# Reordering the first half-width feed-forward products around the late mix statistics in the output-projection tail

A Trainium2 kernel in Tile, reviewed for correctness before it was run.

## The reference

~~~python
import jax, jax.numpy as jnp
from jax import lax
import numpy as np
D_MODEL = 1024
BATCH = 1
SEQ = 512
DEPTH = 1
CHUNK = 64
PLE_DIM = 256
EPS = 1e-6
D_SGU = 1024
SGU_BLOCK = 128
SGU_HEADS = 8
SGU_HEAD_DIM = D_SGU // SGU_HEADS
D_CONV = 1024
CONV_WIDTH = 31
D_POOL = 1024
POOL_WINDOWS = (2, 4, 8, 16)
POOL_GROUPS = len(POOL_WINDOWS)
POOL_GROUP_DIM = D_POOL // POOL_GROUPS
N_BRANCH = 3
D_IN = 2 * D_SGU + 2 * D_CONV + D_POOL + N_BRANCH * D_MODEL
SPLITS = (2 * D_SGU, 2 * D_SGU + 2 * D_CONV, 2 * D_SGU + 2 * D_CONV + D_POOL)
D_FF = -(-8 * D_MODEL // (3 * 256)) * 256
kernel_name = "hybrid_sgu_conformer_pool_block"
def rms_norm(x, g):
    xf = x.astype(jnp.float32)
    y = xf * lax.rsqrt(jnp.mean(xf * xf, axis=-1, keepdims=True) + EPS)
    return (y * g.astype(jnp.float32)).astype(x.dtype)
def layer_norm(x, g, b):
    xf = x.astype(jnp.float32)
    mu = jnp.mean(xf, axis=-1, keepdims=True)
    xc = xf - mu
    var = jnp.mean(xc * xc, axis=-1, keepdims=True)
    y = xc * lax.rsqrt(var + EPS) * g.astype(jnp.float32) + b.astype(jnp.float32)
    return y.astype(x.dtype)
def sgu_mask():
    c = jnp.arange(SGU_BLOCK) // CHUNK
    return c[None, :] <= c[:, None]
def spatial_gating(z, w_s, b_s, g_v, b_v):
    u, v = jnp.split(z, 2, axis=-1)
    v = layer_norm(v, g_v, b_v)
    bsz, s, _ = v.shape
    nb = s // SGU_BLOCK
    v = v.reshape(bsz, nb, SGU_BLOCK, SGU_HEADS, SGU_HEAD_DIM)
    w = jnp.where(sgu_mask()[None], w_s, jnp.zeros_like(w_s))
    mixed = jnp.einsum('hij,bnjhc->bnihc', w, v) + b_s.T[None, None, :, :, None]
    return u * mixed.reshape(bsz, s, D_SGU)
def conformer_conv(z, w_dw, b_dw, g_ln, b_ln):
    a, gate = jnp.split(z, 2, axis=-1)
    h = a * jax.nn.sigmoid(gate)
    h = lax.conv_general_dilated(
        h, w_dw, window_strides=(1,), padding=((CONV_WIDTH - 1, 0),),
        dimension_numbers=('NWC', 'WIO', 'NWC'),
        feature_group_count=D_CONV) + b_dw
    h = layer_norm(h, g_ln, b_ln)
    return jax.nn.silu(h)
def multiscale_pool(z, w_pool, s_pool):
    bsz, s, _ = z.shape
    zf = z.astype(jnp.float32)
    cs = jnp.cumsum(zf, axis=1)
    t = jnp.arange(1, s + 1, dtype=jnp.float32)
    outs = []
    for gi, w in enumerate(POOL_WINDOWS):
        sl = slice(gi * POOL_GROUP_DIM, (gi + 1) * POOL_GROUP_DIM)
        c = cs[..., sl]
        prev = jnp.pad(c[:, :s - w], ((0, 0), (w, 0), (0, 0)))
        cnt = jnp.minimum(t, float(w))[None, :, None]
        outs.append((c - prev) / cnt - zf[..., sl])
    pooled = jnp.stack(outs, axis=2).astype(z.dtype)
    mixed = jnp.einsum('bsgc,gcd->bsgd', pooled, w_pool)
    return mixed.reshape(bsz, s, D_POOL) * s_pool
def setup_inputs(seed: int = 0) -> dict:
    key = jax.random.key(seed)
    ks = jax.random.split(key, 32)
    f32 = jnp.float32
    def nrm(k, shape, scale):
        return jax.random.normal(k, shape, f32) * scale
    def gain(k, shape):
        return 1.0 + 0.05 * jax.random.normal(k, shape, f32)
    L = DEPTH
    return {
        "x": nrm(ks[0], (BATCH, SEQ, D_MODEL), 1.0),
        "p": nrm(ks[1], (DEPTH, BATCH, SEQ, PLE_DIM), 1.0),
        "g_mix_pre": gain(ks[2], (L, D_MODEL)),
        "w_in": nrm(ks[3], (L, D_MODEL, D_IN), D_MODEL ** -0.5),
        "w_sgu_s": nrm(ks[4], (L, SGU_HEADS, SGU_BLOCK, SGU_BLOCK), SGU_BLOCK ** -0.5),
        "b_sgu_s": 1.0 + 0.1 * jax.random.normal(ks[5], (L, SGU_HEADS, SGU_BLOCK), f32),
        "g_sgu_v": gain(ks[6], (L, D_SGU)),
        "b_sgu_v": nrm(ks[7], (L, D_SGU), 0.02),
        "w_sgu_out": nrm(ks[8], (L, D_SGU, D_MODEL), D_SGU ** -0.5),
        "w_dw": nrm(ks[9], (L, CONV_WIDTH, 1, D_CONV), CONV_WIDTH ** -0.5),
        "b_dw": nrm(ks[10], (L, D_CONV), 0.02),
        "g_conv_ln": gain(ks[11], (L, D_CONV)),
        "b_conv_ln": nrm(ks[12], (L, D_CONV), 0.02),
        "w_conv_out": nrm(ks[13], (L, D_CONV, D_MODEL), D_CONV ** -0.5),
        "w_pool": nrm(ks[14], (L, POOL_GROUPS, POOL_GROUP_DIM, POOL_GROUP_DIM), POOL_GROUP_DIM ** -0.5),
        "s_pool": 1.0 + 0.1 * jax.random.normal(ks[15], (L, D_POOL), f32),
        "w_pool_out": nrm(ks[16], (L, D_POOL, D_MODEL), D_POOL ** -0.5),
        "w_out": nrm(ks[17], (L, D_MODEL, D_MODEL), D_MODEL ** -0.5),
        "g_mix_post": gain(ks[18], (L, D_MODEL)),
        "g_ffn_pre": gain(ks[19], (L, D_MODEL)),
        "w_ffn_in": nrm(ks[20], (L, D_MODEL, 2 * D_FF), D_MODEL ** -0.5),
        "w_ffn_out": nrm(ks[21], (L, D_FF, D_MODEL), D_FF ** -0.5),
        "g_ffn_post": gain(ks[22], (L, D_MODEL)),
        "w_ple": nrm(ks[23], (L, PLE_DIM, D_MODEL), PLE_DIM ** -0.5),
        "w_ple_gate": nrm(ks[24], (L, D_MODEL, D_MODEL), D_MODEL ** -0.5),
    }
def reference(x, p, g_mix_pre, w_in, w_sgu_s, b_sgu_s, g_sgu_v, b_sgu_v, w_sgu_out,
              w_dw, b_dw, g_conv_ln, b_conv_ln, w_conv_out, w_pool, s_pool, w_pool_out,
              w_out, g_mix_post, g_ffn_pre, w_ffn_in, w_ffn_out, g_ffn_post,
              w_ple, w_ple_gate):
    h = x
    bsz, s, _ = x.shape
    for i in range(DEPTH):
        hn = rms_norm(h, g_mix_pre[i])
        proj = hn @ w_in[i]
        z_sgu, z_conv, z_pool, z_gate = jnp.split(proj, SPLITS, axis=-1)
        br_a = spatial_gating(jax.nn.gelu(z_sgu), w_sgu_s[i], b_sgu_s[i],
                              g_sgu_v[i], b_sgu_v[i]) @ w_sgu_out[i]
        br_b = conformer_conv(z_conv, w_dw[i], b_dw[i],
                              g_conv_ln[i], b_conv_ln[i]) @ w_conv_out[i]
        br_c = multiscale_pool(z_pool, w_pool[i], s_pool[i]) @ w_pool_out[i]
        gates = jax.nn.sigmoid(z_gate).reshape(bsz, s, N_BRANCH, D_MODEL)
        merged = gates[:, :, 0] * br_a + gates[:, :, 1] * br_b + gates[:, :, 2] * br_c
        h = h + rms_norm(merged @ w_out[i], g_mix_post[i])
        hn = rms_norm(h, g_ffn_pre[i])
        f_gate, f_up = jnp.split(hn @ w_ffn_in[i], 2, axis=-1)
        f = (jax.nn.silu(f_gate) * f_up) @ w_ffn_out[i]
        h = h + rms_norm(f, g_ffn_post[i])
        h = h + jax.nn.sigmoid(h @ w_ple_gate[i]) * (p[i] @ w_ple[i])
    return h
_drawn_inputs = setup_inputs
def setup_inputs(seed=0):
    import zlib
    import numpy as np
    out = dict(_drawn_inputs(seed))
    spreads = {}
    factors = {'g_sgu_v': 3.367, 'b_sgu_v': 8.0, 'b_dw': 3.926, 'g_conv_ln': 2.706, 'b_conv_ln': 8.0}
    for name, (base, spread) in spreads.items():
        noise = np.random.default_rng([zlib.crc32(name.encode()), seed]).standard_normal(out[name].shape)
        drawn = base * np.exp(spread * noise) if base else spread * noise
        out[name] = __import__('jax').numpy.asarray(drawn.astype(out[name].dtype))
    for name, factor in factors.items():
        out[name] = (out[name] * factor).astype(out[name].dtype)
    return out
~~~

## The kernel before

This version read memory that it had not written, or went out of bounds:

~~~text
RuntimeError: Attempt to read data for sbuf tensor o_inv_4193 (id: 533) accessed memory that's potentially conflicting with
  - o_sq_3996 (line 93, id: 503)
~~~

~~~python
from contextlib import ExitStack, contextmanager
import concourse.bass as bass
import concourse.tile as tile
from concourse import mybir
from concourse._compat import with_exitstack
F32 = mybir.dt.float32
F32R = mybir.dt.float32r
BF16 = mybir.dt.bfloat16
I32 = mybir.dt.int32
AF = mybir.ActivationFunctionType
ALU = mybir.AluOpType
PSUM = bass.MemoryType.PSUM
P = 128
T = 512
H = 256
D = 1024
KT = D // P
NB = T // P
Q = 32
NQ = P // Q
WIDTH = 31
DFF = 2816
FT = DFF // P
EPS = 1e-6
WINDOWS = (2, 4, 8, 16)
GROUPS = (0, 1, 2, 3)
RSQRT_SEED = 1597404670.0
RSQRT_C1, RSQRT_C2, RSQRT_S = 1.50821101, 0.50740908, 0.375 ** 0.2
HALVES = (slice(0, H), slice(H, T))
FULL = slice(0, T)
VECS = (
    "g_mix_pre", "b_dw", "g_conv_ln", "b_conv_ln", "s_pool",
    "g_mix_post", "g_ffn_pre", "g_ffn_post", "b_sgu_s",
)
N_VEC = len(VECS) * KT
N_RAW = 3
N_FIRST = 2 * N_RAW * P
N_WARM = 8
TAPS = (4, 4, 5, 2, 5)
TAPS_U = 4
X_AHEAD = (1, 2, 4, 8, 8, 8, 8, 8)
DMA_K = 5
STAT_K, STAT_A, STAT_H = 3, 18, 7
K_HALF = 3
MIX_CUT = ((0,), (1,))
MIX_SUM = (0, 1)
PLE_STAT = 2
PLE_CUT = {4: (0,), 5: (1,), 6: (2, 3, 4, 5, 6, 7)}
class InOrder:
    def __init__(self, tc):
        self.tc, self.on = tc, False
    def engine(self, engine):
        order = self
        class Engine:
            def __getattr__(self, name):
                op = getattr(engine, name)
                def call(*args, **kw):
                    inst = op(*args, **kw)
                    return order.tc.keep_in_program_order(inst) if order.on else inst
                return call
        return Engine()
    @contextmanager
    def __call__(self, on=True):
        was, self.on = self.on, on
        yield
        self.on = was
@with_exitstack
def hybrid_block(
    ctx: ExitStack,
    tc: tile.TileContext,
    xT, pT, vecs, gb_v, w_first, w_sgu, w_mix, w_pool, w_ffn_in, w_ffn_out, w_ple, w_ple_gate, out,
):
    nc = tc.nc
    order = InOrder(tc)
    dve, act_e = order.engine(nc.vector), order.engine(nc.scalar)
    pe_order = InOrder(tc)
    pe = pe_order.engine(order.engine(nc.tensor))
    dram = ctx.enter_context(tc.tile_pool(name="dram", bufs=KT, space=bass.MemoryType.DRAM))
    const = ctx.enter_context(tc.tile_pool(name="const", bufs=1))
    stream = ctx.enter_context(tc.tile_pool(name="stream", bufs=3))
    wide = ctx.enter_context(tc.tile_pool(name="wide", bufs=2))
    act = ctx.enter_context(tc.tile_pool(name="act", bufs=8))
    tmp = ctx.enter_context(tc.tile_pool(name="tmp", bufs=6))
    stat = ctx.enter_context(tc.tile_pool(name="stat", bufs=2))
    psum = ctx.enter_context(tc.tile_pool(name="psum", bufs=7, space=PSUM))
    def bank(name):
        return psum.tile([P, T], F32, tag="ps", name=name)
    def wide_tile(name):
        return wide.tile([P, KT, T], F32, tag="wide", name=name)
    def slot(tag, name, dt=F32R, shape=(2, T)):
        return act.tile([P, *shape], dt, tag=tag, name=name, bufs=6 if tag == "tm" else 8)
    def t2(name, n=T):
        return tmp.tile([P, n], F32, tag="t2", name=name)
    def row(name):
        return stat.tile([P, T], F32, tag="row", name=name)
    vec = const.tile([P, N_VEC + WIDTH * KT], F32, name="vec")
    x_all = wide_tile("x_all")
    first_all = wide.tile([P, KT * T], F32, tag="wide", name="first_all")
    first_raw = []
    def first_cuts(k):
        return ((0, 2 * P), (2 * P, N_FIRST)) if k == 0 else ((0, N_FIRST),)
    nc.scalar.dma_start(out=vec[:, :N_VEC], in_=vecs[:, :N_VEC])
    x_ahead = 0
    for k in range(KT):
        if k < 5:
            first_raw.append(first_all[:, k * N_FIRST:(k + 1) * N_FIRST])
        else:
            first_raw.append(slot("hn", "first_raw", F32, (D,))[:, :N_FIRST])
        while x_ahead < X_AHEAD[k]:
            nc.sync.dma_start(out=x_all[:, x_ahead], in_=xT[:, x_ahead])
            x_ahead += 1
        for c0, c1 in first_cuts(k):
            nc.sync.dma_start(out=first_raw[k][:, c0:c1], in_=w_first[k][:, c0:c1])
    def col(name, k):
        i = VECS.index(name) * KT + k
        return vec[:, i:i + 1]
    def tap(k, j):
        i = N_VEC + k * WIDTH + j
        return vec[:, i:i + 1]
    mean_mat = const.tile([P, P], F32R, name="mean_mat")
    dve.memset(mean_mat.bitcast(F32), 1.0 / D)
    warm = const.tile([P, 1], F32, name="warm")
    act_e.copy(warm, mean_mat.bitcast(F32)[:, :1])
    warm_up = const.tile([P, T], BF16, name="warm_up")
    dve.memset(warm_up, 0.0)
    ps = psum.tile([P, T], F32, tag="pst", name="ps_warm", bufs=1)
    for n in N_WARM * (T,) + (H,):
        pe.matmul(ps[:, :n], lhsT=warm_up[:, :P], rhs=warm_up[:, :n], start=True, stop=True)
    cnt_i = const.tile([P, WINDOWS[-1]], I32, name="cnt_i")
    nc.gpsimd.iota(cnt_i, pattern=[[1, WINDOWS[-1]]], base=1, channel_multiplier=0)
    rcnt = const.tile([P, WINDOWS[-1]], F32, name="rcnt")
    dve.tensor_copy(rcnt, cnt_i)
    dve.reciprocal(rcnt, rcnt)
    def split(hi, lo, src):
        act_e.copy(hi, src)
        dve.tensor_tensor(out=lo, in0=src, in1=hi, op=ALU.subtract)
    def split_scaled(hi, lo, src, scale):
        act_e.activation(out=hi, in_=src, func=AF.Copy, scale=scale)
        dve.scalar_tensor_tensor(out=lo, in0=src, scalar=scale, in1=hi,
                                       op0=ALU.mult, op1=ALU.subtract)
    def split_dma(hi, lo, src):
        act_e.copy(hi, src)
        act_e.activation(out=lo, in_=src, func=AF.Copy, scale=-1.0)
        nc.gpsimd.dma_start(out=lo, in_=src, accum_op=ALU.add)
    class Weights:
        AHEAD = 2
        def __init__(self):
            self.todo, self.ready, self.split = [], [], split_dma
        def add(self, src, tag=None):
            self.todo.append((src, tag))
        def _next(self):
            src, tag = self.todo.pop(0)
            n = src.shape[1]
            raw = stream.tile([P, D], F32, tag="raw", name="raw")
            nc.sync.dma_start(out=raw[:, :n], in_=src)
            if tag is None:
                hi = stream.tile([P, D], F32R, tag="hi", name="hi")
                lo = stream.tile([P, D], F32R, tag="lo", name="lo")
            else:
                hi = slot(tag, "w_hi", shape=(D,))
                lo = slot(tag, "w_lo", shape=(D,))
            self.split(hi[:, :n], lo[:, :n], raw[:, :n])
            self.ready.append((hi, lo))
        def ahead(self, n):
            while self.todo and len(self.ready) < n:
                self._next()
        def get(self, ahead=AHEAD):
            self.ahead(1)
            got = self.ready.pop(0)
            self.ahead(ahead)
            return got
    weights = Weights()
    def mm3(out, wh, wl, xh, xl, first, last):
        pe.matmul(out, lhsT=wh, rhs=xh, start=first, stop=False)
        pe.matmul(out, lhsT=wh, rhs=xl, start=False, stop=False)
        pe.matmul(out, lhsT=wl, rhs=xh, start=False, stop=last)
    def blk(w, k):
        return w[:, k * P:(k + 1) * P]
    def product(ps, w, acts, hs=FULL, k0=0, last=True, between=None):
        hi, lo = w
        for i, a in enumerate(acts):
            if between and 2 * i == len(acts):
                between()
            mm3(ps[:, hs], blk(hi, i), blk(lo, i), a[:, 0, hs], a[:, 1, hs],
                k0 + i == 0, last and i == len(acts) - 1)
    def product_k_outer(banks, blocks, acts, hs, ks=range(KT), started=False, between=None):
        done = 0
        for k in ks:
            for w, x in ((0, 0), (1, 0), (0, 1)):
                for ps, block in zip(banks, blocks):
                    if between:
                        between(done)
                    done += 1
                    pe.matmul(ps[:, hs], lhsT=blk(block[w], k), rhs=acts[k][:, x, hs],
                              start=k == w == x == 0 and not started,
                              stop=k == len(acts) - 1 and x == 1)
    background = []
    def drain(n):
        for _ in range(min(n, len(background))):
            with order():
                background.pop(0)()
    def rsqrt(y, a, t):
        dve.tensor_scalar(out=y.bitcast(I32), in0=a.bitcast(I32), scalar1=-0.5,
                          scalar2=RSQRT_SEED, op0=ALU.mult, op1=ALU.add)
        dve.tensor_tensor(out=t, in0=y, in1=y, op=ALU.mult)
        dve.scalar_tensor_tensor(out=t, in0=t, scalar=-RSQRT_C2 * RSQRT_S, in1=a,
                                 op0=ALU.mult, op1=ALU.mult)
        dve.scalar_tensor_tensor(out=y, in0=t, scalar=RSQRT_C1 * RSQRT_S, in1=y,
                                 op0=ALU.add, op1=ALU.mult)
        third_order(y, a, t)
    def table_rsqrt(y, a, t):
        table_guess(y, a)
        third_order(y, a, t)
    def table_guess(y, a):
        act_e.activation(out=y, in_=a, func=AF.Abs_reciprocal_sqrt, scale=RSQRT_S ** -2)
    def load_table(func):
        act_e.activation(out=warm, in_=mean_mat.bitcast(F32)[:, :1], func=func)
    def third_order(y, a, t):
        dve.tensor_tensor(out=t, in0=y, in1=y, op=ALU.mult)
        dve.tensor_tensor(out=t, in0=t, in1=a, op=ALU.mult)
        dve.scalar_tensor_tensor(out=t, in0=t, scalar=-10.0 / 3.0 * RSQRT_S ** 2, in1=t,
                                 op0=ALU.add, op1=ALU.mult)
        dve.scalar_tensor_tensor(out=y, in0=t, scalar=5.0 * RSQRT_S ** 4, in1=y,
                                 op0=ALU.add, op1=ALU.mult)
    def channel_mean(sums, halves=None):
        ps = psum.tile([P, T], F32, tag="pst", name="ps_stat", bufs=1)
        ps = ps[:, :sums.shape[1]]
        if halves is None:
            pe.matmul(ps, lhsT=mean_mat.bitcast(F32), rhs=sums, start=True, stop=True)
        else:
            for i, half in enumerate(halves):
                pe.matmul(ps, lhsT=mean_mat, rhs=half, start=i == 0, stop=i == 1)
        return ps
    def split_sums(sums):
        n = sums.shape[1]
        if n == T:
            halves = [tmp.tile([P, T], F32R, tag="t2", name="sum_half") for _ in range(2)]
        else:
            both = tmp.tile([P, 2, n], F32R, tag="t2", name="sum_half")
            halves = [both[:, i] for i in range(2)]
        split(*halves, sums)
        return halves
    def inv_rms(sums, y, halves=None, rsqrt=rsqrt):
        rsqrt(y, channel_mean(sums, halves), t2("rs_t", sums.shape[1]))
    def square(src, name="sq"):
        sq = t2(name, src.shape[1])
        act_e.activation(out=sq, in_=src, func=AF.Square)
        return sq
    def add_square(sums, src, i, engine):
        if i == 0:
            act_e.activation(out=sums, in_=src, func=AF.Square)
        else:
            add_sq(sums, square(src), i, engine)
    def add_sq(sums, sq, i, engine):
        if i == 1:
            dve.scalar_tensor_tensor(out=sums, in0=sq, scalar=EPS * D / P, in1=sums,
                                     op0=ALU.add, op1=ALU.add)
        else:
            engine.tensor_tensor(out=sums, in0=sums, in1=sq, op=ALU.add)
    C_U, C_V, C_A, C_G, C_P, C_M = 0, 8, 16, 24, 32, 40
    S_SGU, S_CONV, S_POOL, S_OUT = 64, 72, 80, 88
    N_HALF = 2
    N_PAIR = 3
    def add_mix(*blocks):
        for b in blocks:
            weights.add(w_mix[b])
    for k in range(N_RAW, KT):
        add_mix(C_A + k, C_G + k)
    add_mix(*range(C_V, C_V + 8))
    weights.add(w_sgu, "tm")
    add_mix(*range(C_U, C_U + 8))
    SGU_LAG = 6
    for n in range(KT + SGU_LAG):
        if n < KT:
            add_mix(C_M + n)
        if n >= SGU_LAG:
            add_mix(S_SGU + n - SGU_LAG)
    for g in GROUPS:
        add_mix(C_P + 2 * g, C_P + 2 * g + 1)
        if 0 < g < GROUPS[-1]:
            weights.add(w_pool[g - 1])
    POOL_LAG = 3
    for n in range(KT + POOL_LAG):
        if n < KT:
            add_mix(C_M + 16 + n)
        if n == 0:
            weights.add(w_pool[GROUPS[-2]])
        if n == POOL_LAG:
            weights.add(w_pool[GROUPS[-1]])
        if n >= POOL_LAG:
            add_mix(S_POOL + n - POOL_LAG)
    add_mix(*range(C_M + 8, C_M + 16))
    add_mix(*range(S_CONV, S_CONV + KT))
    for n in range(KT):
        weights.add(w_mix[S_OUT + n], "tm" if KT - N_HALF <= n < KT - 1 else None)
    for b in range(2 * FT):
        weights.add(w_ffn_in[b], "br" if b < 4 else "tm" if 6 <= b < 9 else None)
    ffn_out_cuts = ((0, 8), (8, 15), (15, 22))
    N_LAST = 3
    def add_out(n, c):
        c0, c1 = ffn_out_cuts[c]
        weights.add(w_ffn_out[n][:, c0 * P:c1 * P])
    for n in range(KT - 2):
        for c in range(3):
            add_out(n, c)
    for n, c in ((KT - 2, 0), (KT - 1, 0), (KT - 2, 1), (KT - 2, 2)):
        add_out(n, c)
    weights.add(pT, "hn")
    weights.add(w_ple[0], "hn")
    add_out(KT - 1, 1)
    add_out(KT - 1, 2)
    weights.add(w_ple[1], "hn")
    for n in range(KT):
        weights.add(w_ple_gate[n], "hn" if n == 0 else None)
    xg = [slot("br", f"xg{k}") for k in range(KT)]
    x_sums = row("x_sums")
    first = []
    for k in range(KT):
        if k < 7:
            pair = [slot("cv" if k < 4 else "tm", "first", shape=(D,)) for _ in range(2)]
        else:
            pair = [stream.tile([P, D], F32R, tag=t, name=t) for t in ("hi", "lo")]
        first.append([w[:, :N_FIRST] for w in pair])
    def x_high(k):
        act_e.activation(out=xg[k][:, 0], in_=x_all[:, k], func=AF.Copy, scale=col("g_mix_pre", k))
    def x_low(k):
        dve.scalar_tensor_tensor(out=xg[k][:, 1], in0=x_all[:, k], scalar=col("g_mix_pre", k),
                                 in1=xg[k][:, 0], op0=ALU.mult, op1=ALU.subtract)
    def w_split(k):
        for c0, c1 in first_cuts(k):
            hi, lo = (w[:, c0:c1] for w in first[k])
            (split_dma if k >= DMA_K else split)(hi, lo, first_raw[k][:, c0:c1])
    def x_square(k):
        add_square(x_sums, x_all[:, k], k, dve)
    h_conv = [slot("cv", f"h_conv{i}", F32) for i in range(4)]
    acc = [slot("cv", f"acc{i}", F32) for i in range(4)]
    def h_of(k):
        return h_conv[k // 2][:, k % 2, :]
    def acc_of(k):
        return acc[k // 2][:, k % 2, :]
    def conv_first(k):
        dve.tensor_scalar(out=acc_of(k), in0=h_of(k), scalar1=tap(k, WIDTH - 1),
                                    scalar2=col("b_dw", k), op0=ALU.mult, op1=ALU.add)
    def conv_tap(k, s):
        dve.scalar_tensor_tensor(
            out=acc_of(k)[:, s:], in0=h_of(k)[:, :T - s], scalar=tap(k, WIDTH - 1 - s),
            in1=acc_of(k)[:, s:], op0=ALU.mult, op1=ALU.add)
    def conv_add(k):
        if k == 1:
            nc.gpsimd.tensor_tensor(out=conv_sum, in0=acc_of(0), in1=acc_of(1), op=ALU.add)
        elif k > 1:
            nc.gpsimd.tensor_tensor(out=conv_sum, in0=conv_sum, in1=acc_of(k), op=ALU.add)
    def queue_conv(k):
        background.append(lambda: conv_first(k))
        for s in range(1, WIDTH):
            background.append(lambda s=s: conv_tap(k, s))
        background.append(lambda: conv_add(k))
    def glu(k, ps_a, ps_g, scale=None):
        sig = t2("sig")
        src = ps_g
        if scale is not None:
            dve.tensor_tensor(out=sig, in0=ps_g, in1=scale, op=ALU.mult)
            src = sig
        act_e.activation(out=sig, in_=src, func=AF.Sigmoid)
        if scale is not None:
            dve.tensor_tensor(out=sig, in0=sig, in1=scale, op=ALU.mult)
        dve.tensor_tensor(out=h_of(k), in0=ps_a, in1=sig, op=ALU.mult)
        queue_conv(k)
    hn = [slot("hn", f"hn{k}") for k in range(KT)]
    x_inv = row("x_inv")
    conv_sum = row("conv_sum")
    banks = [bank("ps_first") for _ in range(2 * N_RAW)]
    def first_product(k, passes, js=range(2 * N_RAW)):
        for w, a in passes:
            for j in js:
                pe.matmul(banks[j], lhsT=blk(first[k][w], j), rhs=xg[k][:, a],
                          start=k == 0 and w == a == 0, stop=k == KT - 1 and w == 1)
    passes = ((0, 0), (0, 1), (1, 0))
    with order():
        (c0, c1), cut = first_cuts(0)
        hi, lo = (w[:, c0:c1] for w in first[0])
        dve.tensor_copy(hi, first_raw[0][:, c0:c1])
        x_high(0)
        dve.tensor_tensor(out=lo, in0=first_raw[0][:, c0:c1], in1=hi, op=ALU.subtract)
        x_low(0)
        hi, lo = (w[:, slice(*cut)] for w in first[0])
        split(hi, lo, first_raw[0][:, slice(*cut)])
        first_product(0, passes, range(c1 // P))
        first_product(0, passes, range(c1 // P, 2 * N_RAW))
        x_square(0)
        x_high(1)
        w_split(1)
        x_low(1)
        x_square(1)
        x_square(2)
        first_product(1, passes)
        x_high(2)
        w_split(2)
        x_low(2)
        for k in range(3, 6):
            x_square(k)
        first_product(2, passes)
        x_high(3)
        w_split(3)
        for k in range(6, KT):
            x_square(k)
        x_low(3)
        for k in (4, 5):
            x_high(k)
            w_split(k)
            if k == 4:
                x_halves = split_sums(x_sums)
            x_low(k)
        first_product(3, passes[:2])
        ps_x = channel_mean(x_sums, x_halves)
        first_product(3, passes[2:])
        for k in range(4, KT):
            if k >= 6:
                x_high(k)
                w_split(k)
        weights.ahead(2)
        weights.split = split
        rsqrt(x_inv, ps_x, t2("rs_t"))
        x_low(6)
        x_low(7)
        low = None
        for i in range(KT):
            t = t2("nrm")
            dve.scalar_tensor_tensor(out=t, in0=x_all[:, i], scalar=col("g_mix_pre", i),
                                     in1=x_inv, op0=ALU.mult, op1=ALU.mult)
            act_e.copy(hn[i][:, 0], t)
            if low:
                low()
            low = lambda i=i, t=t: dve.tensor_tensor(out=hn[i][:, 1], in0=t, in1=hn[i][:, 0],
                                                     op=ALU.subtract)
        low()
        for k in range(4, KT):
            first_product(k, passes)
    nc.sync.dma_start(out=vec[:, N_VEC:], in_=vecs[:, N_VEC:])
    for k in range(N_RAW):
        glu(k, banks[2 * k], banks[2 * k + 1], x_inv)
    for k in range(N_RAW, KT):
        pair = []
        for _ in range(2):
            ps = bank("ps_ag")
            w = weights.get()
            with order():
                product(ps, w, hn)
            pair.append(ps)
            drain(TAPS[0])
        glu(k, *pair)
    def natural(dst, evacuate, taps):
        for c in range(2):
            banks = [bank("ps_nat") for _ in range(NB)]
            for kk in range(4):
                hi, lo = weights.get()
                for b in range(NB):
                    if b == NB // 2:
                        yield c, kk, 0
                    ts = slice(b * P, (b + 1) * P)
                    for j in range(2):
                        k = 2 * kk + j
                        a = hn[k]
                        ws = slice(j * T, (j + 1) * T)
                        pe.matmul(banks[b], lhsT=a[:, 0, ts], rhs=hi[:, ws],
                                         start=k == 0, stop=False)
                        pe.matmul(banks[b], lhsT=a[:, 1, ts], rhs=hi[:, ws],
                                         start=False, stop=False)
                        pe.matmul(banks[b], lhsT=a[:, 0, ts], rhs=lo[:, ws],
                                         start=False, stop=k == KT - 1)
                drain(taps)
                if kk == 3:
                    for b in range(NB):
                        evacuate(dst, b, c, banks[b])
                yield c, kk, 1
    def blocks_of(t):
        return t.rearrange("p a b -> p (a b)").rearrange("p (g n a) -> p n g a", n=NB, a=Q)
    def of_head(t, h):
        return t[:, h]
    def grouped(t):
        return t.rearrange("p (g a) -> p g a", a=Q)
    v_tile = wide_tile("v_all")
    v_all = blocks_of(v_tile)
    v_stats = const.tile([P, NB, 2, 6], F32, name="v_stats")
    def v_gelu(dst, b, c, ps):
        v = dst[:, b, c * T // Q:(c + 1) * T // Q]
        act_e.activation(out=v, in_=grouped(ps), func=AF.Gelu_apprx_tanh)
        dve.bn_stats(out=v_stats[:, b, c, :], in_=v)
    g_bc = slot("tm", "g_bc", F32, (D,))
    nc.sync.dma_start(out=g_bc, in_=gb_v[0:1, :].broadcast_to([P, D]))
    b_bc = slot("tm", "b_bc", F32, (D,))
    nc.sync.dma_start(out=b_bc, in_=gb_v[1:2, :].broadcast_to([P, D]))
    for _ in natural(v_all, v_gelu, TAPS[1]):
        pass
    mv = const.tile([P, NB, 2], F32, name="v_mv")
    for b in range(NB):
        dve.bn_aggr(out=mv[:, b, :], in_=v_stats[:, b])
    v_a = const.tile([P, NB], F32, name="v_a")
    v_y = const.tile([P, NB], F32, name="v_y")
    v_t = const.tile([P, NB], F32, name="v_t")
    dve.tensor_scalar(out=v_a, in0=mv[:, :, 1], scalar1=EPS, scalar2=None, op0=ALU.add)
    rsqrt(v_y, v_a, v_t)
    def v_norm(b):
        dve.tensor_scalar(out=v_all[:, b], in0=v_all[:, b], scalar1=mv[:, b, 0:1],
                                scalar2=v_y[:, b:b + 1], op0=ALU.subtract, op1=ALU.mult)
    def v_gain(b):
        dve.tensor_tensor(out=v_all[:, b], in0=v_all[:, b], in1=grouped(g_bc), op=ALU.mult)
        nc.gpsimd.tensor_tensor(out=v_all[:, b], in0=v_all[:, b], in1=grouped(b_bc), op=ALU.add)
    background[:0] = [lambda f=f, b=b: f(b) for b in range(NB) for f in (v_norm, v_gain)]
    sg_hi, sg_lo = weights.get()
    for w in (sg_hi, sg_lo):
        masked = w.rearrange("p (h i) -> p h i", h=KT)
        dve.memset(masked[64:128, :, 0:64].bitcast(F32), 0.0)
    u_tile = wide_tile("u_all")
    u_all = blocks_of(u_tile)
    def u_gelu(dst, b, c, ps):
        act_e.activation(out=dst[:, b, c * T // Q:(c + 1) * T // Q], in_=grouped(ps),
                         func=AF.Gelu_apprx_tanh)
    sgu_T = [None] * KT
    def mix_head(h):
        cs = slice(h * P, (h + 1) * P)
        vs = slot("tm", "v_split")
        split(vs[:, 0], vs[:, 1], of_head(v_tile, h))
        ps = bank("ps_mix")
        mm3(ps, sg_hi[:, cs], sg_lo[:, cs], vs[:, 0], vs[:, 1], True, True)
        gated, corners = t2("gated"), t2("corners")
        sgu_T[h] = slot("br", f"sgu{h}")
        with order():
            dve.scalar_tensor_tensor(out=gated, in0=ps, scalar=col("b_sgu_s", h),
                                     in1=of_head(u_tile, h), op0=ALU.add, op1=ALU.mult)
            dve.transpose(out=corners, in_=gated)
        home = dram.tile([P, T], F32, name="home")
        for i in range(NQ):
            nc.sync.dma_start(
                out=home[:, i * P:(i + 1) * P].rearrange("(q a) f -> a q f", q=NQ),
                in_=corners[i * Q:(i + 1) * Q].rearrange("a (q f) -> a q f", q=NQ))
        nc.sync.dma_start(out=sgu_T[h][:, 1].bitcast(F32), in_=home)
    def split_head(h):
        hi, lo = sgu_T[h][:, 0], sgu_T[h][:, 1]
        with order():
            act_e.copy(hi, lo.bitcast(F32))
        dve.tensor_tensor(out=lo, in0=lo.bitcast(F32), in1=hi, op=ALU.subtract)
    heads = {(1, 0): ((), (0,)), (1, 1): ((), (1,)), (2, 1): ((), (2,)),
             (3, 0): ((0,), ()), (3, 1): ((1,), (3,))}
    for c, kk, behind in natural(u_all, u_gelu, 0):
        pe_order.on = c == 1 or kk == 3
        done, mixed = heads.get((kk, behind), ((), ())) if c == 1 else ((), ())
        for h in done:
            split_head(h)
        for h in mixed:
            mix_head(h)
        if behind:
            drain(TAPS_U)
    pe_order.on = False
    merged = wide_tile("merged")
    def gate_tile(dst, taps, between=None):
        ps = bank("ps_gate")
        w = weights.get()
        half = KT // 2 if between else KT
        product(ps, w, hn[:half], last=not between)
        if between:
            between()
            product(ps, [h[:, half * P:] for h in w], hn[half:], k0=half)
        act_e.activation(out=dst, in_=ps, func=AF.Sigmoid)
        drain(taps)
    def branch_tile(acts, taps):
        ps = bank("ps_br")
        product(ps, weights.get(), acts)
        drain(taps)
        return ps
    for n in range(KT + SGU_LAG):
        if n < KT:
            gate_tile(merged[:, n, :], TAPS[2])
        if n < SGU_LAG:
            for h in ((), (2,), (3,), (4,), (5, 6), (7,))[n]:
                split_head(h)
            for h in ((4,), (5, 6), (7,), (), (), ())[n]:
                mix_head(h)
        else:
            i = n - SGU_LAG
            ps = branch_tile(sgu_T, TAPS[2])
            gate = merged[:, i, :].rearrange("p (n i b) -> p i n b", n=NB, i=NQ)
            dve.tensor_tensor(out=gate, in0=ps.rearrange("p (i n b) -> p i n b", n=NB, i=NQ),
                              in1=gate, op=ALU.mult)
    z_all = wide_tile("z_all")
    pool_T = [None] * KT
    pooled = [None] * 4
    def pool_windows(gi):
        w = WINDOWS[gi]
        z = z_all[:, 2 * gi:2 * gi + 2, :]
        cur, d = z, 1
        while d < w:
            nxt = slot("tm", "win", F32)
            nc.gpsimd.tensor_tensor(out=nxt[:, :, d:], in0=cur[:, :, d:], in1=cur[:, :, :T - d], op=ALU.add)
            nc.gpsimd.tensor_copy(nxt[:, :, :d], cur[:, :, :d])
            cur, d = nxt, 2 * d
        head = rcnt[:, None, :w].broadcast_to([P, 2, w])
        dve.tensor_tensor(out=cur[:, :, :w], in0=cur[:, :, :w], in1=head, op=ALU.mult)
        dve.tensor_tensor(out=cur[:, :, :w], in0=cur[:, :, :w], in1=z[:, :, :w], op=ALU.subtract)
        dve.scalar_tensor_tensor(out=cur[:, :, w:], in0=cur[:, :, w:], scalar=1.0 / w,
                                       in1=z[:, :, w:], op0=ALU.mult, op1=ALU.subtract)
        hi = slot("tm", "pl_hi")
        lo = slot("tm", "pl_lo")
        split(hi, lo, cur)
        pooled[gi] = hi, lo
    def pool_map(gi):
        wh, wl = weights.get()
        hi, lo = pooled[gi]
        for j in range(2):
            n = 2 * gi + j
            ps = bank("ps_pool")
            for k in range(2):
                s = slice(k * 256 + j * P, k * 256 + (j + 1) * P)
                mm3(ps, wh[:, s], wl[:, s], hi[:, k], lo[:, k], k == 0, k == 1)
            pool_T[n] = slot("br", f"pool{n}")
            split_scaled(pool_T[n][:, 0], pool_T[n][:, 1], ps, col("s_pool", n))
    for g in GROUPS:
        for n in (2 * g, 2 * g + 1):
            ps = bank("ps_z")
            product(ps, weights.get(), hn)
            act_e.copy(z_all[:, n, :], ps)
            drain(TAPS[3])
        pool_windows(g)
        if 0 < g < GROUPS[-1]:
            pool_map(g - 1)
    gates = []
    maps = {0: lambda: pool_map(GROUPS[-2]), POOL_LAG: lambda: pool_map(GROUPS[-1])}
    for n in range(KT + POOL_LAG):
        if n < KT:
            gates.append(t2("gate"))
            gate_tile(gates[n], TAPS[4], maps.get(n))
        if n == KT + POOL_LAG - 1:
            drain(len(background))
            conv_halves = split_sums(conv_sum)
        if n >= POOL_LAG:
            i = n - POOL_LAG
            ps = branch_tile(pool_T, TAPS[4])
            t = t2("br")
            dve.tensor_tensor(out=t, in0=ps, in1=gates[i], op=ALU.mult)
            nc.gpsimd.tensor_tensor(out=merged[:, i, :], in0=merged[:, i, :], in1=t, op=ALU.add)
    ps_mu = channel_mean(conv_sum, conv_halves)
    var_sum = row("var_sum")
    conv_inv = row("conv_inv")
    conv_T = [slot("br", f"conv{k}") for k in range(KT)]
    def ln_center(k):
        dve.tensor_tensor(out=acc_of(k), in0=acc_of(k), in1=ps_mu, op=ALU.subtract)
        add_square(var_sum, acc_of(k), k, dve)
    def ln_out(k):
        a = acc_of(k)
        dve.tensor_tensor(out=a, in0=a, in1=conv_inv, op=ALU.mult)
        act_e.activation(out=a, in_=a, func=AF.Silu, scale=col("g_conv_ln", k), bias=col("b_conv_ln", k))
        split(conv_T[k][:, 0], conv_T[k][:, 1], a)
    for k in range(KT):
        ln_center(k)
    inv_rms(var_sum, conv_inv, split_sums(var_sum))
    for k in range(KT):
        ln_out(k)
    gate_b = wide_tile("gate_b")
    for n in range(KT):
        gate_tile(gate_b[:, n, :], 0)
    mix_T = [slot("hn", f"mix{k}") for k in range(KT)]
    for n in range(KT):
        ps = branch_tile(conv_T, 0)
        t = t2("br")
        dve.tensor_tensor(out=t, in0=ps, in1=gate_b[:, n, :], op=ALU.mult)
        dve.tensor_tensor(out=t, in0=t, in1=merged[:, n, :], op=ALU.add)
        split(mix_T[n][:, 0], mix_T[n][:, 1], t)
    o_all = wide_tile("o_all")
    h_all = wide_tile("h_all")
    for k in range(0, KT, 2):
        nc.sync.dma_start(out=h_all[:, k:k + 2], in_=xT[:, k:k + 2])
    class Residual:
        def __init__(self, o, hs, y, dst, scale):
            self.o, self.hs, self.y, self.dst, self.scale = o, hs, y, dst, scale
            self.low = None
        def tile(self, k, hs=None):
            hs = hs or self.hs
            d, s, h = self.dst[k], self.scale(k), h_all[:, k, hs]
            t = self.o[:, k, hs]
            dve.tensor_tensor(out=t, in0=t, in1=self.y[:, hs], op=ALU.mult)
            self.flush()
            dve.tensor_tensor(out=h, in0=h, in1=t, op=ALU.add)
            act_e.activation(out=d[:, 0, hs], in_=h, func=AF.Copy, scale=s)
            self.low = lambda: dve.scalar_tensor_tensor(
                out=d[:, 1, hs], in0=h, scalar=s, in1=d[:, 0, hs], op0=ALU.mult, op1=ALU.subtract)
        def flush(self):
            if self.low:
                self.low()
            self.low = None
    hg = [slot("cv", f"hg{k}") for k in range(KT)]
    o_sums = row("o_sums")
    h_sums = row("h_sums")
    h_inv = row("h_inv")
    def mix_tile(n, w, hs, between=None):
        ps = bank("ps_o")
        product(ps, w, mix_T, hs, between=between)
        sq = None
        if n == 0:
            act_e.activation(out=o_sums[:, hs], in_=ps[:, hs], func=AF.Square)
        else:
            sq = square(ps[:, hs], "o_sq")
        act_e.activation(out=o_all[:, n, hs], in_=ps[:, hs], func=AF.Copy, scale=col("g_mix_post", n))
        return sq
    def add_mixed(sq, n, hs):
        if n:
            add_sq(o_sums[:, hs], sq, n, dve)
    def ffn_gain(k):
        return col("g_ffn_pre", k)
    def square_h(k, hs):
        sq = o_all[:, k, hs] if k else h_sums[:, hs]
        act_e.activation(out=sq, in_=h_all[:, k, hs], func=AF.Square)
    def add_h(k, hs):
        if k:
            add_sq(h_sums[:, hs], o_all[:, k, hs], k, dve)
    lo_half, hi_half = HALVES
    with order():
        load_table(AF.Abs_reciprocal_sqrt)
        for n in range(KT - N_HALF):
            sq = mix_tile(n, weights.get(2), FULL)
            add_mixed(sq, n, FULL)
            weights.ahead((3, 4, 6, 7, 8, 8)[n])
        late = [weights.get(0) for _ in range(N_HALF)]
        blocks = [weights.get(0) for _ in range(2 * N_PAIR)]
        for i in range(N_HALF):
            n = KT - N_HALF + i
            add_mixed(mix_tile(n, late[i], lo_half), n, lo_half)
        o_inv = t2("o_inv")
        res = Residual(o_all, lo_half, o_inv, hg, ffn_gain)
        sqs, hi_halves = [], []
        def add_next():
            if sqs:
                add_mixed(*sqs.pop(0), hi_half)
        for i in range(N_HALF):
            n = KT - N_HALF + i
            mean = (lambda: inv_rms(o_sums[:, lo_half], o_inv[:, lo_half],
                                    rsqrt=table_rsqrt)) if i == 0 else None
            sqs.append((mix_tile(n, late[i], hi_half, mean), n))
            for k in MIX_CUT[i]:
                res.tile(k)
                if k in MIX_SUM:
                    add_next()
                    if not sqs and i:
                        hi_halves += split_sums(o_sums[:, hi_half])
        banks = [bank("ps_f") for _ in range(2 * N_PAIR)]
        def mean_ahead(done):
            if done == STAT_A:
                ps_o, y, t = channel_mean(o_sums[:, hi_half], hi_halves), o_inv[:, hi_half], t2("rs_t", H)
                table_guess(y, ps_o)
                res.tile(K_HALF - 1)
                third_order(y, ps_o, t)
        product_k_outer(banks, blocks, hg, lo_half, range(1), between=mean_ahead)
        for k in range(K_HALF):
            res.tile(k, hi_half)
        for k in range(K_HALF, KT):
            res.tile(k, FULL)
            square_h(k - K_HALF, FULL)
            if k > K_HALF:
                add_h(k - K_HALF - 1, FULL)
        res.flush()
        for k in range(KT - K_HALF, KT):
            square_h(k, FULL)
        for k in range(KT - K_HALF - 1, KT):
            add_h(k, FULL)
        h_halves = split_sums(h_sums)
        weights.ahead(2)
        product_k_outer(banks, blocks, hg, lo_half, range(1, K_HALF))
        product_k_outer(banks, blocks, hg, hi_half, range(K_HALF), started=True)
        product_k_outer(banks, blocks, hg, FULL, range(K_HALF, STAT_H))
        inv_rms(h_sums, h_inv, h_halves)
        product_k_outer(banks, blocks, hg, FULL, range(STAT_H, KT))
    f_T = []
    def swiglu(ps_g, ps_u):
        i = len(f_T)
        g = t2("silu")
        dve.tensor_tensor(out=g, in0=ps_g, in1=h_inv, op=ALU.mult)
        act_e.activation(out=g, in_=g, func=AF.Silu)
        f = t2("f")
        dve.tensor_tensor(out=f, in0=ps_u, in1=h_inv, op=ALU.mult)
        dve.tensor_tensor(out=f, in0=f, in1=g, op=ALU.mult)
        d = slot("hn" if i < 8 else "br" if i < 16 else "tm", f"f{i}")
        f_T.append(d)
        split(d[:, 0], d[:, 1], f)
    def ffn_tile(ahead=2):
        ps = bank("ps_f")
        product(ps, weights.get(ahead), hg)
        return ps
    with order():
        pair = [ffn_tile(0)]
        swiglu(banks[0], banks[1])
        pair.append(ffn_tile(1))
        swiglu(banks[2], banks[3])
        weights.ahead(2)
        swiglu(banks[4], banks[5])
        swiglu(*pair)
    for i in range(N_PAIR + 1, FT):
        swiglu(ffn_tile(), ffn_tile())
    o2_all = wide_tile("o2_all")
    h2 = [slot("cv", f"h2_{k}") for k in range(KT)]
    f_sums = row("f_sums")
    def evacuate(ps, n):
        add_square(f_sums, ps, n, dve)
        act_e.activation(out=o2_all[:, n], in_=ps, func=AF.Copy, scale=col("g_ffn_post", n))
    def ffn_out(ps, n, c, w):
        c0, c1 = ffn_out_cuts[c]
        product(ps, w, f_T[c0:c1], FULL, c0, c1 == FT)
    for n in range(KT - 2):
        ps = bank("ps_fo")
        for c in range(3):
            ffn_out(ps, n, c, weights.get())
        evacuate(ps, n)
    ple = [slot("br", f"ple{i}", F32) for i in range(4)]
    def ple_product(n, w, p, hs=FULL, between=None):
        ps = bank("ps_ple")
        for k in range(2):
            s = slice((2 * (n % 4) + k) * P, (2 * (n % 4) + k + 1) * P)
            ts = slice(k * T + hs.start, k * T + hs.stop)
            for i, (a, b) in enumerate(((0, 0), (0, 1), (1, 0))):
                pe.matmul(ps[:, hs], lhsT=w[a][:, s], rhs=p[b][:, ts],
                          start=k == i == 0, stop=k == 1 and i == 2)
                if between and i == 2:
                    between()
                    between = None
        return ps
    def gate_of(ps, hs):
        g = t2("pg", hs.stop - hs.start)
        act_e.activation(out=g, in_=ps[:, hs], func=AF.Sigmoid)
        return g
    def finish(g, n, hs, embedded):
        dve.tensor_tensor(out=g, in0=g, in1=embedded[:, hs], op=ALU.mult)
        dve.tensor_tensor(out=g, in0=g, in1=h_all[:, n, hs], op=ALU.add)
        nc.sync.dma_start(out=out[:, n, hs], in_=g)
    with order():
        load_table(AF.Abs_reciprocal_sqrt)
        ps, ps_last = bank("ps_fo"), bank("ps_fo")
        ffn_out(ps, KT - 2, 0, weights.get(2))
        ffn_out(ps_last, KT - 1, 0, weights.get(1))
        w = weights.get(1)
        ffn_out(ps, KT - 2, 1, w)
        weights.ahead(3)
        w = weights.get(2)
        ffn_out(ps, KT - 2, 2, w)
        p_w, w_ple_0 = weights.get(0), weights.get(0)
        weights.ahead(3)
        evacuate(ps, KT - 2)
        last = [weights.get(0), weights.get(0)]
        weights.ahead(3)
        ffn_out(ps_last, KT - 1, 1, last[0])
        weights.ahead(4)
        ffn_out(ps_last, KT - 1, 2, last[1])
        evacuate(ps_last, KT - 1)
        f_halves = split_sums(f_sums)
        w_ple_1 = weights.get(0)
        blocks = [weights.get(0) for _ in range(N_LAST)]
        f_inv = t2("f_inv")
        res = Residual(o2_all, FULL, f_inv, h2, lambda k: 1.0)
        for n in range(KT - 1):
            ps = ple_product(n, w_ple_1 if n >= 4 else w_ple_0, p_w, FULL,
                             (lambda: inv_rms(f_sums, f_inv, f_halves, table_rsqrt))
                             if n == PLE_STAT else None)
            act_e.copy(ple[n // 2][:, n % 2], ps)
            for k in PLE_CUT.get(n, ()):
                res.tile(k)
        res.flush()
        banks = [bank("ps_pg") for _ in range(N_LAST)]
        product_k_outer(banks, blocks, h2, FULL)
        weights.ahead(2)
        for n in range(N_LAST):
            finish(gate_of(banks[n], FULL), n, FULL, ple[n // 2][:, n % 2])
        for n in range(N_LAST, KT - 1):
            ps = bank("ps_pg")
            product(ps, weights.get(), h2)
            finish(gate_of(ps, FULL), n, FULL, ple[n // 2][:, n % 2])
        ps = bank("ps_pg")
        product(ps, weights.get(), h2)
        gates = [gate_of(ps, hs) for hs in HALVES]
        for g, hs in zip(gates, HALVES):
            finish(g, KT - 1, hs, ple_product(KT - 1, w_ple_1, p_w, hs))
def _blocks(w):
    k, n = w.shape
    return w.reshape(k // P, P, n // P, P).transpose(2, 1, 0, 3).reshape(n // P, P, k)
def _wide_blocks(w):
    return w.reshape(4, 2, P, 2, T).transpose(3, 0, 2, 1, 4).reshape(8, P, D)
def _arrays(x, p, g_mix_pre, w_in, w_sgu_s, b_sgu_s, g_sgu_v, b_sgu_v, w_sgu_out, w_dw, b_dw,
            g_conv_ln, b_conv_ln, w_conv_out, w_pool, s_pool, w_pool_out, w_out, g_mix_post,
            g_ffn_pre, w_ffn_in, w_ffn_out, g_ffn_post, w_ple, w_ple_gate):
    import numpy as np
    def per_channel(a):
        return a.reshape(KT, P).T
    named = {
        "g_mix_pre": g_mix_pre, "b_dw": b_dw, "g_conv_ln": g_conv_ln, "b_conv_ln": b_conv_ln,
        "s_pool": s_pool, "g_mix_post": g_mix_post, "g_ffn_pre": g_ffn_pre,
        "g_ffn_post": g_ffn_post, "b_sgu_s": b_sgu_s,
    }
    taps = w_dw[0, :, 0, :].reshape(WIDTH, KT, P).transpose(2, 1, 0).reshape(P, KT * WIDTH)
    w_in = w_in[0]
    both = w_ffn_in[0].reshape(D, 2, FT, P).transpose(0, 2, 1, 3).reshape(D, 2 * DFF)
    return {
        "xT": x[0].T.reshape(KT, P, T).transpose(1, 0, 2),
        "pT": p[0, 0].T.reshape(2, P, T).transpose(1, 0, 2).reshape(P, 2 * T),
        "vecs": np.concatenate([per_channel(named[n][0]) for n in VECS] + [taps], axis=1),
        "gb_v": np.concatenate([g_sgu_v, b_sgu_v], axis=0),
        "w_first": w_in[:, 2 * D:4 * D].reshape(KT, P, 2, KT, P)[:, :, :, :N_RAW]
        .transpose(0, 1, 3, 2, 4).reshape(KT, P, N_FIRST),
        "w_sgu": w_sgu_s[0].transpose(2, 0, 1).reshape(P, D),
        "w_mix": np.concatenate(
            [_wide_blocks(w_in[:, :D]), _wide_blocks(w_in[:, D:2 * D]), _blocks(w_in[:, 2 * D:])]
            + [_blocks(w[0]) for w in (w_sgu_out, w_conv_out, w_pool_out, w_out)], axis=0),
        "w_pool": w_pool[0].reshape(4, 2, P, 256).transpose(0, 2, 1, 3).reshape(4, P, 512),
        "w_ffn_in": _blocks(both),
        "w_ffn_out": _blocks(w_ffn_out[0]),
        "w_ple": w_ple[0].reshape(2, P, 2, 4, P).transpose(2, 1, 3, 0, 4).reshape(2, P, D),
        "w_ple_gate": _blocks(w_ple_gate[0]),
    }
def kernel(**inputs):
    import numpy as np
    import concourse.bacc as bacc
    from concourse.bass_utils import run_bass_kernel_spmd
    nc = bacc.Bacc("TRN2", target_bir_lowering=False, num_devices=1)
    arrays, args = {}, {}
    for name, a in _arrays(**inputs).items():
        a = np.ascontiguousarray(a)
        arrays[f"in_{name}"] = a
        args[name] = nc.dram_tensor(f"in_{name}", a.shape, mybir.dt.from_np(a.dtype), kind="ExternalInput").ap()
    args["out"] = nc.dram_tensor("out_dram", (P, KT, T), F32, kind="ExternalOutput").ap()
    with tile.TileContext(nc, schedule_with_timeline_sim=True) as tc:
        hybrid_block(tc, **args)
    r = run_bass_kernel_spmd(nc, [arrays], core_ids=[0])
    got = np.asarray(r.results[0]["out_dram"])
    return np.ascontiguousarray(got.transpose(1, 0, 2).reshape(D, T).T).reshape(1, T, D)
~~~

## The change

After the output projection, the second half of the token columns still needs its RMS statistic while the first half can already feed the feed-forward products. The change runs all three early k blocks (`range(K_HALF)`) on the low half in one call and moves the statistic to matmul 22 of that stream through `STAT_A`. The statistic matmul, the table guess and the residual tile of block 2 then overlap with TensorE work. The separate `range(1, K_HALF)` call on the low half is dropped because its work is now in the first call.

~~~diff
--- before.py
+++ after.py
@@ -39,9 +39,9 @@
 TAPS = (4, 4, 5, 2, 5)
 TAPS_U = 4
 X_AHEAD = (1, 2, 4, 8, 8, 8, 8, 8)
 DMA_K = 5
-STAT_K, STAT_A, STAT_H = 3, 18, 7
+STAT_K, STAT_A, STAT_H = 3, 22, 7
 K_HALF = 3
 MIX_CUT = ((0,), (1,))
 MIX_SUM = (0, 1)
 PLE_STAT = 2
@@ -747,9 +747,9 @@
                 ps_o, y, t = channel_mean(o_sums[:, hi_half], hi_halves), o_inv[:, hi_half], t2("rs_t", H)
                 table_guess(y, ps_o)
                 res.tile(K_HALF - 1)
                 third_order(y, ps_o, t)
-        product_k_outer(banks, blocks, hg, lo_half, range(1), between=mean_ahead)
+        product_k_outer(banks, blocks, hg, lo_half, range(K_HALF), between=mean_ahead)
         for k in range(K_HALF):
             res.tile(k, hi_half)
         for k in range(K_HALF, KT):
             res.tile(k, FULL)
@@ -762,9 +762,8 @@
         for k in range(KT - K_HALF - 1, KT):
             add_h(k, FULL)
         h_halves = split_sums(h_sums)
         weights.ahead(2)
-        product_k_outer(banks, blocks, hg, lo_half, range(1, K_HALF))
         product_k_outer(banks, blocks, hg, hi_half, range(K_HALF), started=True)
         product_k_outer(banks, blocks, hg, FULL, range(K_HALF, STAT_H))
         inv_rms(h_sums, h_inv, h_halves)
         product_k_outer(banks, blocks, hg, FULL, range(STAT_H, KT))
~~~

## The check

The check is the build for the chip, then a run in the instruction-level simulator with its race detector on. The run must end, and the outputs must be finite and agree with the reference within bounds. The ways it can end:

A. it passes
B. a data race: two accesses to the same memory (SBUF, PSUM or DRAM) that nothing orders, a PSUM bank conflict among them
C. a semaphore race: a wait that different increments can meet, or an increment or clear that is not ordered with a wait and can change what the wait sees
D. deadlock or hang: instructions wait on each other for ever, whether the build finds the cycle, the simulator stops, or the run times out
E. NaN or inf turns up in an output or on the way
F. wrong values: finite, but they differ from the reference by more than the check allows
G. a read of memory that was never written or still holds another tile's data, or an access out of bounds
H. the build refuses the kernel: no space, an operand or instruction that the hardware rules do not allow, or a check of the builder such as low-precision accumulation
I. the chip stops the program with an error

## The review, before the run

**Does the hook fire?** `product_k_outer` issues 3 passes × 6 banks = 18 matmuls per k. With `range(1)`, `done` ran 0..17, so `done == 18` never matched. `o_inv[:, hi_half]` was then read unwritten, which is the reported error. With `range(K_HALF)`, `done` runs 0..53 and 22 is reached at k=1, pass (0,0), bank 4. `hi_halves` is filled by then: at i=1, `add_next()` empties `sqs` and `hi_halves += split_sums(...)` runs. `o_inv[:, hi_half]` is therefore written before `res.tile(k, hi_half)`. The old fault is closed.

**Operands of the longer product.** `Residual.tile(k)` writes only the high part, `d[:, 0, hs]`. The low part `d[:, 1, hs]` is deferred in `self.low` until the next `tile` or `flush`. On the low half:
- `hg[0]`: high from `res.tile(0)`, low flushed inside `res.tile(1)`. Both are traced before the product, so its x=1 pass at `done` 12..17 is safe.
- `hg[1]`: high from `res.tile(1)`. Its low is flushed inside `res.tile(K_HALF - 1)` at `done == 22`. Its x=1 pass is at 30..35, so it is safe.
- `hg[2]`: high written by `res.tile(2)` at 22 and read at 36..47, so it is safe. Its low is only stored in `self.low`. Nothing in `mean_ahead` after that calls `flush`, and the hook does nothing for any other `done`. The x=1 pass at 48..53 reads `acts[2][:, 1, lo_half]`. The write comes later, when `res.tile(0, hi_half)` calls `self.flush()`.

This is the place that deserves the least trust. Six matmuls read 256 columns per partition of `hg[2]` that no traced instruction has written. Dependencies follow trace order, so the later DVE write is made to wait for those reads instead of feeding them. `order()` also fixes the order on DVE, ACT and PE.

**What those bytes hold.** `hg` uses tag `cv` with 8 slots, previously held by the `h_conv` and `acc` tiles. The slot passes to `hg[2]` at its first write, which covers only `[:, 0, lo_half]`. The unwritten part still belongs to the old convolution tile. `o_inv` was in the same state in the previous run: low half written, high half read while it still belonged to `o_sq`. The simulator refused that read. The earlier layout placed `range(1, K_HALF)` after the high-half residual tiles, which would have flushed block 2's low had the hook fired.

**If it were not refused.** The third pass of k=2 on the low half would multiply stale data and is never redone. The later calls cover `hi_half` for k 0..2 and `FULL` from `K_HALF`.

**Other suspicions**
- PSUM groups: `start` occurs once per bank at k=0. `hi_half` uses `started=True`. By the Trainium skill's "PSUM — Partial Sum Buffer" page, a first matmul clears bits over the whole bank, so the untouched columns are overwritten on first use. Safe and unchanged.
- Statistic bank: `channel_mean` uses the separate tag `pst`, outside the six `ps_f` banks. Safe.
- Slots: around the hook, `t2` must hold `o_inv`, the packed `sum_half` and `rs_t`; older `o_sq` tiles have had their last use. This fits six, with no slot cycle in sight.
- Engine order at the hook: PE waits for `hi_halves`, ACT for `ps_o`, DVE for the guess. All producers are earlier in trace order, so there is no deadlock.
- Weights: `blocks` were fetched before the product, and `weights.ahead(2)` keeps its place after `split_sums(h_sums)`. Safe.
- `third_order(y, ps_o, t)`: one PSUM input per DVE instruction. Safe.
- Closures: `d`, `s`, `h`, `hs` are locals of each `tile` call, so the deferred low writes the right region, only too late.
- Shapes: the new calls use half-width slices already used elsewhere. No bounds issue.

Chances: A 2%, B 1%, C 0.5%, D 1%, E 0.5%, F 2%, G 92%, H 0.5%, I 0.5%.

Forecast: G

## The result

The version read memory that it had not written, or went out of bounds.

~~~text
RuntimeError: Attempt to read data for sbuf tensor hg2_3881 (id: 481) accessed memory that's potentially conflicting with
  - h_conv2_150 (line 91, id: 44)
~~~

## The repair

A later version passed the same check. Against the failing version:

~~~diff
--- before.py
+++ after.py
@@ -748,7 +748,7 @@
                 table_guess(y, ps_o)
                 res.tile(K_HALF - 1)
                 third_order(y, ps_o, t)
-        product_k_outer(banks, blocks, hg, lo_half, range(K_HALF), between=mean_ahead)
+        product_k_outer(banks, blocks, hg, lo_half, range(K_HALF - 1), between=mean_ahead)
         for k in range(K_HALF):
             res.tile(k, hi_half)
         for k in range(K_HALF, KT):
@@ -763,6 +763,7 @@
             add_h(k, FULL)
         h_halves = split_sums(h_sums)
         weights.ahead(2)
+        product_k_outer(banks, blocks, hg, lo_half, range(K_HALF - 1, K_HALF))
         product_k_outer(banks, blocks, hg, hi_half, range(K_HALF), started=True)
         product_k_outer(banks, blocks, hg, FULL, range(K_HALF, STAT_H))
         inv_rms(h_sums, h_inv, h_halves)
~~~

## Which parts matter

Each of these was run through the same check:

- only the part of the repair at lines 751 to 751 (from `product_k_outer(banks, blocks, hg, lo_half, range(K_HALF), between=mea`) of the failing version: gave wrong values ("output 0 (1, 512, 1024): relative error 7.153e-02 (under 2e-2 is asked for); farthest at (0, 1, 125): 2.7461323738098145 for 3.6651902198791504")
- only the part of the repair at lines 766 to 766 (from `product_k_outer(banks, blocks, hg, hi_half, range(K_HALF), started=Tru`) of the failing version: read memory that it had not written, or went out of bounds, as before

## Why

**The fault.** `product_k_outer(banks, blocks, hg, lo_half, range(K_HALF), between=mean_ahead)` reads the low part of `hg[2]` on the low half before any instruction has written it.

`Residual.tile` does not complete a block. It writes the high part at once with `act_e.activation(out=d[:, 0, hs], ...)`. The low part `d[:, 1, hs]` is only stored in `self.low`, and it is issued by the `self.flush()` inside the next `tile` call or by an explicit `res.flush()`.

**The count.** Each k issues 3 passes over 6 banks, which is 18 matmuls. The pass order is `((0, 0), (1, 0), (0, 1))`, so the third pass is the one that reads `acts[k][:, 1, hs]`.

- k = 0 takes `done` 0 to 17. `hg[0]` has its low part, because `res.tile(1)` flushed it before the product.
- k = 1 takes 18 to 35. The hook at `done == STAT_A`, 22, runs `res.tile(K_HALF - 1)`. This flushes the low part of `hg[1]` before its third pass at 30 to 35. It also writes the high part of `hg[2]`.
- k = 2 takes 36 to 53. The first two passes read the high part and are served. The third, 48 to 53, reads `hg[2][:, 1, lo_half]`, which is still only a stored lambda.

The flush comes from `res.tile(0, hi_half)`, in the loop after the product. In code order the DVE write is therefore traced after the reads that need it.

**The message.** `hg` takes slots of tag `cv`, which `h_conv` and `acc` held before. The first write to `hg[2]` gives it the slot but covers only the high part on the low half. The low part's bytes still belong to the old tile, and the simulator names the pair: `hg2_3881` against `h_conv2_150`.

**The repair.** Line 751 shortens the first call to `range(K_HALF - 1)`. That is 36 matmuls, still enough for `done` to reach 22, and its matmuls no longer read `hg[2]`.

The added line after `weights.ahead(2)` issues `range(K_HALF - 1, K_HALF)` on the low half. By then `res.tile(0, hi_half)` has flushed the missing low part.

The runs of the parts separate the two lines:

- With line 751 alone, the read error is gone but the values are wrong, with relative error 7.153e-02. The k = 2 terms on the low half are then issued nowhere. Later calls cover only `hi_half` for k below 3 and `FULL` from k = 3. The farthest element is at token 1, inside the low half, which agrees.
- With the added line alone, the early read remains and the run fails as before. Had it got further, k = 2 on the low half would also have been added twice (not run).

Together the two lines cure the fault: the same products are issued, each after its operand, and the values pass.

`STAT_A = 22` is not at fault, since the repair keeps it. The change did cure the previous failure. With `range(1)`, `done` stopped at 17, so a hook at 18 never ran.

**Not settled.** The message does not say which matmul raised it; the count leaves only 48 to 53. A `res.flush()` inside `mean_ahead`, after `res.tile(K_HALF - 1)`, would also put the write before the read, but this was not run.

## On a chip

By the code, it would do harm on a chip too. Six matmuls would multiply weights with old convolution data in place of the low part of `hg[2]`, and that pass is never repeated, so the low-half sums in six banks would be finite but wrong. This rests on the code alone; no chip run or skill page shows it.

## The review in hindsight

The review was right, in letter and cause. The deciding step was treating a block as two writes with different times: "The low part `d[:, 1, hs]` is deferred in `self.low` until the next `tile` or `flush`."

It then numbered the matmuls and compared each x=1 pass with the flush that serves it. This cleared `hg[0]` (12 to 17) and `hg[1]` (30 to 35, after the hook at 22), and left `hg[2]` at 48 to 53 with no flush until `res.tile(0, hi_half)`.

It also chose G over F for a stated reason: the slot is claimed by a partial write, so the unwritten bytes still belong to an earlier `cv` tile. It supported this with the previous run's `o_inv` message. The result named exactly such a pair, `hg2_3881` and `h_conv2_150`.

It noted as well that the earlier layout ran `range(1, K_HALF)` after the flush. The passing repair restores that position for k = 2.

## What to carry to other kernels

When a helper defers part of its output to its next call, moving a consumer earlier needs a check of every part it reads, not only the part written at once. Number the consumer's instructions, mark where each deferred write is issued, and look hardest at the last block, whose flush may come only after the consumer. When a loop range is then shortened, confirm that the dropped trips are issued elsewhere exactly once: here, removing the early read alone gave wrong values.
